# A change to a kernel

A Trainium2 kernel in raw Bass. Each change is traced through the code before it is run; then its result is given, and at the end why.

## The inputs

From the reference program:

~~~python
D_MODEL = 1024
BATCH = 1
SEQ = 1024
DEPTH = 1
N_Q_HEADS = 8
N_KV_HEADS = 2
HEAD_DIM = 64
WINDOW = 128
ATTN_BLOCK = WINDOW
ROPE_THETA = 10000.0
MLSTM_HEADS = 4
MLSTM_HEAD_DIM = 128
MLSTM_CHUNK = 64
CONV_WIDTH = 4
D_FF = -(-8 * D_MODEL // (3 * 256)) * 256
NORM_EPS = 1e-6
ATTN_Q_WIDTH = N_Q_HEADS * HEAD_DIM
ATTN_KV_WIDTH = N_KV_HEADS * HEAD_DIM
MLSTM_WIDTH = MLSTM_HEADS * MLSTM_HEAD_DIM
IN_SPLIT_SIZES = (ATTN_Q_WIDTH, ATTN_KV_WIDTH, ATTN_KV_WIDTH,
                  MLSTM_WIDTH, MLSTM_WIDTH, MLSTM_WIDTH, MLSTM_WIDTH,
                  MLSTM_HEADS, MLSTM_HEADS, D_MODEL, D_MODEL)
IN_WIDTH = sum(IN_SPLIT_SIZES)
RET_HEADS = 8
DSA_HEADS = 8
RET_WIDTH = RET_HEADS * HEAD_DIM
DSA_WIDTH = DSA_HEADS * HEAD_DIM
MIX_WIDTH = RET_WIDTH + DSA_WIDTH
IDX_HEADS = 8
IDX_DIM = 64
TOPK_MAX = 256
RET_CHUNK = 128
Q_BLOCK = 128
D_FF_2 = 2816
CONV_WIDTH_2 = 3
EPS = 1e-6
_drawn_inputs = setup_inputs
def setup_inputs(seed=0):
    out = dict(first_inputs(seed))
    for name, value in second_inputs(seed + 1).items():
        if name != "x":
            out[name + "_2"] = value
    return out
def setup_inputs(seed=0):
    import zlib
    import numpy as np
    out = dict(_drawn_inputs(seed))
    spreads = {}
    factors = {'conv_b': 8.0,
     'attn_sinks': 7.722,
     'mix_norm_post_2': 4.027,
     'ffn_norm_pre_2': 3.753,
     'ffn_norm_post_2': 5.511,
     'conv_b_2': 7.57}
    for name, (base, spread) in spreads.items():
        noise = np.random.default_rng([zlib.crc32(name.encode()), seed]).standard_normal(out[name].shape)
        drawn = base * np.exp(spread * noise) if base else spread * noise
        out[name] = __import__('jax').numpy.asarray(drawn.astype(out[name].dtype))
    for name, factor in factors.items():
        out[name] = (out[name] * factor).astype(out[name].dtype)
    return out
~~~

## The kernel

This version passes the check below. Parts that the changes do not touch are left out, as marked.

~~~python
import itertools
import numpy as np
from contextlib import ExitStack
import concourse.bass as bass
from concourse import mybir
F32 = mybir.dt.float32
R32 = mybir.dt.float32r
I32 = mybir.dt.int32
ALU = mybir.AluOpType
ACT = mybir.ActivationFunctionType
AX = mybir.AxisListType
P = 128
SEQ = 1024
D = 1024
TB = SEQ // P
# ... lines 16 to 19 left out
QH, KVH, HD = 8, 2, 64
# ... lines 21 to 29 left out
TOPK = 256
# ... lines 31 to 70 left out
    core.cursor = min(core.cursor, at)
# ... lines 72 to 92 left out
def in_chunks(eng, round_, chain=None, per=0):
# ... lines 94 to 104 left out
        self.core, self.nc, self.loads, self.rest = core, core.nc, loads, rest
# ... lines 106 to 144 left out
        nc, ps = self.nc, self.core.ps
# ... lines 146 to 169 left out
        nc, modc, ps, col = self.nc, self.modc, self.core.ps, self.col
        chain = Chain(dve, self.own)
# ... lines 172 to 257 left out
        self.core, self.wt, self.acc, self.modc, self.cst, self.col = core, wt, acc, modc, cst, col
# ... lines 259 to 332 left out
def rows_phase(core, stage, h, wv, chunks, cos, sin, cst, late=None):
    nc = core.nc
    with ExitStack() as scope:
# ... lines 336 to 346 left out
        width = [sum(b - a for a, b in ch["cols"]) for ch in chunks]
# ... lines 348 to 363 left out
        with nc.Block() as block:
            @block.sync
            def _(sp):
                def weights(c):
                    for k in range(KD):
# ... lines 369 to 371 left out
                        for a, b in chunks[c]["cols"]:
# ... lines 373 to 470 left out
            def _(act):
                def split(c):
                    for k in range(KD):
                        act.wait_ge(raw_got[k], 16 * sum(len(ch["cols"]) for ch in chunks[:c + 1]))
# ... lines 475 to 511 left out
        self.core, self.nc, self.cst, self.if_rows, self.b_i, self.b_f = core, core.nc, cst, if_rows, b_i, b_f
# ... lines 513 to 585 left out
def window_phase(core, at, h, wv, qT, kT, v, sink, yaT, taps, conv_bias, qkT, soT, gates_of, cst):
    nc, lay = core.nc, core.lay
    n_qk, n_o = 2 * MH, MH
    M, U = n_qk + n_o, 2 * TB
# ... lines 590 to 603 left out
    ps = lambda j: core.ps[:, 2 * j:2 * j + 2, :].rearrange("p b n -> p (b n)")
# ... lines 605 to 799 left out
def recurrent_phase(core, at, h, wv, wba, wbm, qT, kT, v, R, gcol, dec, yaT, soT, w_norm, ya, ym, mT, spill, next_w, cst):
    nc, lay = core.nc, core.lay
    E, KB = MD + 1, MH
    STEPS, EVERY, M = 2 * KD * KD, 12, 2 * KD
# ... lines 804 to 827 left out
    with nc.Block() as block:
# ... lines 829 to 866 left out
        def _(pool):
# ... lines 868 to 884 left out
            for st in range(STEPS):
# ... lines 886 to 898 left out
        def _(pe):
# ... lines 900 to 971 left out
            for st in range(STEPS):
# ... lines 973 to 1089 left out
        def _(act):
# ... lines 1091 to 1120 left out
            for st in range(STEPS):
# ... lines 1122 to 1144 left out
class Up:
    CONV, UNITS = 2, 2
    def __init__(self, core, at, h, wg, wu, spill, late, next_w, conv=None):
        self.core, self.nc, self.h, self.sources, self.spill, self.late, self.conv = core, core.nc, h, (wg, wu), spill, late, conv
# ... lines 1149 to 1219 left out
    def sp(self, sp):
# ... lines 1221 to 1227 left out
        def load(i, s):
            cols = bass.ds(i * (2 * P) + 2 * self.CONV * P, 2 * P)
            sp.dma_start(self.pairs_raw[:, s], self.sources[s][:, :, cols]).then_inc(self.pair_got[s], 16)
# ... lines 1231 to 1310 left out
        nc, core, h = self.nc, self.core, self.h
# ... lines 1312 to 1515 left out
        chain = Chain(dve, self.own)
# ... lines 1517 to 1529 left out
        def old(i, j, before=lambda: None):
# ... lines 1531 to 1626 left out
    def __init__(self, core, at, tile, kt, wv, gain, mix, x_dram, out_dram, cst, h=None, h_gain=None, h_shift=None, late_banks=(5, 7, 1, 3), first=(), acts=None, before=None):
        self.core, self.nc, self.tile, self.kt, self.wv, self.gain, self.mix = core, core.nc, tile, kt, wv, gain, mix
# ... lines 1629 to 1633 left out
        self.late_banks, self.first, self.acts, self.before = late_banks, first, acts, before
# ... lines 1635 to 1961 left out
        chain = Chain(pool, self.summed)
# ... lines 1963 to 2056 left out
    bank = lambda n: (0, 2, 1)[n % 3]
# ... lines 2058 to 2334 left out
                t, q = units[n]
                act.wait_ge(s_done, n + 1)
                if n >= 4:
                    act.wait_ge(added, n - 3)
                src = core.ps[:, 4 + 2 * (n % 2):6 + 2 * (n % 2), :].rearrange("p b n -> p (b n)")[:, 0:SPAN[t]]
                nc.scalar.activation(rel[n % 4][:, 0:SPAN[t]], src, ACT.Relu).then_inc(relu_done, 1)
            stage.scalar(act)
            closing.act(act, ahead)
            for t in range(4, TB):
                closing.new_square(act, t)
            act.wait_ge(small_got, 32)
            for k in range(KD):
                nc.scalar.activation(ws.hi[:, k, :], ws_raw[:, k, :], ACT.Copy).then_inc(ws_hi, 1)
            for t in range(4, TB):
                closing.scale_row_late(act, t)
            parts_high(2)
            copies(0)
            copies(1)
            keys_high(0)
            closing.shape(act, KD)
            closing.shape(act, KD + 1)
            copies(2)
            keys_high(1)
            for n in range(KD + 2, KD + 6):
                closing.shape(act, n)
            copies(3)
            closing.shape(act, KD + 6)
            keys_high(2)
            closing.shape(act, KD + 7)
            parts_out(2, 0)
            parts_out(2, 1)
            parts_high(3)
            keys_high(3)
            copies(4)
            copies(5)
            parts_out(3, 0)
            keys_high(4)
            copies(6)
            parts_out(3, 1)
            keys_high(5)
            copies(7)
            keys_high(6)
            keys_high(7)
            for n in range(len(units)):
                relu(n)
                if n < 4 * RH and n % RH == 2:
                    parts_high(4 + n // RH)
                if n < 4 * RH and n % RH in (4, 7):
                    parts_out(4 + n // RH, n % RH // 6)
        @block.gpsimd
        def _(pool):
            def parts_low(t):
                pool.wait_ge(q_hi, t - 1)
                nc.gpsimd.tensor_tensor(q_rows[:, :, 1, :], rr[:, t % 2, :].rearrange("p (h e) -> p h e", e=HD),
                                        q_rows[:, :, 0, :].bitcast(F32), ALU.subtract).then_inc(q_lo, 1)
            stage.gpsimd(pool)
            closing.pool(pool)
            closing.last_roots()
            for k in range(KD):
                pool.wait_ge(ws_hi, k + 1)
                nc.gpsimd.tensor_tensor(ws.lo[:, k, :], ws_raw[:, k, :], ws.hi[:, k, :].bitcast(F32), ALU.subtract).then_inc(ws_lo, 1)
            parts_low(2)
            for n in range(KD, 2 * KD):
                closing.high(pool, n)
            for t in range(3, TB):
                parts_low(t)
            pool.wait_ge(first_got, 16)
            split_tile(nc, pool, passed, first_hi, 1, first_raw[:, :, :], first_w[:, :, :], first_done)
            pool.wait_ge(first_done, 1)
SPAN = [(t + 1) * P for t in range(TB)]
AT = [sum(SPAN[:t]) for t in range(TB)]
PICKED = range(TOPK // P, TB)
NP_ = len(PICKED)
SUMMED = (NP_ - 3, NP_ - 2, NP_ - 1, NP_ - 4)
LONG, SHORT = range(NP_ - 3, NP_), range(NP_ - 3)
BITS = 31
TOP_STEPS = 15
mask_of = lambda masks, j: masks[:, AT[PICKED[j]] - AT[PICKED[0]]:AT[PICKED[j]] - AT[PICKED[0]] + SPAN[PICKED[j]]]
class TopK:
    def __init__(self, core, scope, bias, tops):
# ... lines 2415 to 2420 stand in the diff
        self.gt = core.sb(scope, "gt", [P, SEQ], mybir.dt.bfloat16)
        self.masked, self.counted, self.above, self.summed, self.chosen, self.joined, self.marked, self.signed, self.cut = (core.sem(n) for n in (
            "masked", "counted", "above", "summed", "chosen", "joined", "marked", "signed", "cut"))
    def rows(self, j):
        return self.bias[:, AT[PICKED[j]]:AT[PICKED[j]] + SPAN[PICKED[j]]]
    def span(self, a, j):
        return a[:, 0:SPAN[PICKED[j]]]
# ... lines 2428 to 2441 stand in the diff
    def cut_rows(self, act):
        for j in range(NP_):
            act.wait_ge(self.signed, j + 1)
            high = self.rows(j).bitcast(mybir.dt.bfloat16).rearrange("p (n two) -> p n two", two=2)[:, :, 1:2]
            self.nc.scalar.activation(mask_of(self.tops, j).unsqueeze(2), high, ACT.Copy).then_inc(self.cut, 1)
    def compared(self, j, n):
        return mask_of(self.tops, j) if n < TOP_STEPS else self.rows(j)
    def compare(self, dve, chain, n, group):
        nc, at, cols = self.nc, self.value(self.cand), slice(group.start, group.stop)
        if n == 0 and group is LONG:
            dve.wait_ge(self.cut, NP_)
        for j in SUMMED:
            if j in group:
                nc.vector.tensor_scalar(mask_of(self.masks, j), self.compared(j, n), at[:, j:j + 1], None, ALU.is_ge).then_inc(self.masked, 1)
        for j in group:
            if j not in SUMMED:
                chain.note(nc.vector.tensor_scalar(mask_of(self.masks, j), self.compared(j, n), at[:, j:j + 1], 0.0, ALU.is_ge, ALU.add,
                                                   accum_out=self.cnt[:, j:j + 1]))
        if n < BITS - 1:
            chain.note(nc.vector.tensor_scalar(self.later[:, cols], self.cand[:, cols], 1 << (BITS - 2 - n), None, ALU.bitwise_or))
    def count(self, act, n):
        for m, j in enumerate(SUMMED):
            act.wait_ge(self.masked, n * len(SUMMED) + (m + 1))
            if n or m:
                act.wait_ge(self.counted, n * len(SUMMED) + m)
            self.nc.scalar.activation(mask_of(self.masks, j), mask_of(self.masks, j), ACT.Copy,
                                      accum_out=self.cnt[:, j:j + 1]).then_inc(self.counted, 1)
    def decide(self, dve, chain, n, group):
# ... lines 2470 to 2476 stand in the diff
        nc, need = self.nc, self.need
        if j == 0:
            chain(nc.vector.tensor_tensor(need[:, :], self.value(self.cand), self.sign[:, :], ALU.mult))
        else:
            dve.wait_ge(self.marked, 2 * j)
        nc.vector.tensor_scalar(self.span(self.gt, j), self.rows(j), self.sign[:, j:j + 1], need[:, j:j + 1], ALU.mult, ALU.is_gt).then_inc(self.above, 1)
        chain(nc.vector.tensor_scalar(self.span(self.eq, j), self.rows(j), self.sign[:, j:j + 1], need[:, j:j + 1], ALU.mult, ALU.is_equal))
    def sum_above(self, act, j):
        act.wait_ge(self.above, j + 1)
        self.nc.scalar.activation(self.span(self.gt, j), self.span(self.gt, j), ACT.Copy, accum_out=self.cnt[:, j:j + 1]).then_inc(self.summed, 1)
    def add_up(self, dve, chain, j):
        e = self.span(self.eq, j)
        chain(self.nc.vector.tensor_tensor_scan(self.span(self.cum, j), e, e, 0.0, ALU.add, ALU.max))
    def choose(self, dve, chain, j):
        nc, e, c, cnt = self.nc, self.span(self.eq, j), self.span(self.cum, j), self.cnt[:, j:j + 1]
        dve.wait_ge(self.summed, j + 1)
        chain(nc.vector.tensor_scalar(cnt, cnt, -1.0, float(TOPK), ALU.mult, ALU.add))
        nc.vector.scalar_tensor_tensor(e, c, cnt, e, ALU.is_le, ALU.mult).then_inc(self.chosen, 1)
    def mark(self, pool, j):
        nc, e = self.nc, self.span(self.eq, j)
        pool.wait_ge(self.chosen, j + 1)
        nc.gpsimd.tensor_tensor(e, e, self.span(self.gt, j), ALU.add).then_inc(self.marked, 1)
        pool.wait_ge(self.marked, 2 * j + 1)
        nc.gpsimd.tensor_scalar(self.rows(j), e, -1.0, -NEG, ALU.add, ALU.mult).then_inc(self.marked, 1)
class Retention:
    def __init__(self, core, scope, mixT, qT, v_d, k_d, kr, vr, gr, sw, cst):
        self.core, self.nc, self.cst, self.mixT, self.qT = core, core.nc, cst, mixT, qT
        self.v_d, self.k_d, self.kr, self.vr, self.gr, self.sw = v_d, k_d, kr, vr, gr, sw
        self.kc, self.qx = core.sb(scope, "k_turned", [P, 4, P]), core.sb(scope, "q_decayed", [P, 4, P])
        self.sq, self.state = core.sb(scope, "square", [P, RH, HD]), core.sb(scope, "state", [P, 4, 2, HD])
        self.ms = core.sb(scope, "mean_sq", [P, 2, RH])
        self.kr_got, self.vr_got = ([core.sem(f"{n}{j}") for j in range(2)] for n in ("kr_got", "vr_got"))
        (self.kz_done, self.qx_done, self.s_done, self.s_out, self.st_ready, self.o_done, self.o_read,
         self.sq_done, self.sum_ready, self.root, self.rows_ready) = (core.sem(n) for n in (
            "kz_done", "qx_done", "s_done", "s_out", "st_ready", "o_done", "o_read", "sq_done", "sum_ready",
            "root", "rows_ready"))
        self.aged = core.sem("aged")
        self.heads = lambda a: a.rearrange("p (h e) -> p h e", e=HD)
    def pairs(self, h):
        return slice(HD * (h % 2), HD * (h % 2) + HD)
    def load(self, sp, r, spilled):
        if r >= 2:
            sp.wait_ge(self.o_done, r - 1)
        sp.wait_ge(spilled[r % 2], 16 * (r // 2 + 1))
        sp.dma_start(self.kr[:, r % 2, :], self.k_d[0, r * P:(r + 1) * P, :]).then_inc(self.kr_got[r % 2], 16)
        sp.wait_ge(spilled[r % 2], 16 * ((TB + r) // 2 + 1))
        sp.dma_start(self.vr[:, r % 2, :], self.v_d[0, r * P:(r + 1) * P, :]).then_inc(self.vr_got[r % 2], 16)
    def turn_keys(self, pe, r):
        pe.wait_ge(self.kr_got[r % 2], 16 * (r // 2 + 1))
        for j in range(4):
            last = self.nc.tensor.transpose(self.core.ps[:, 3, j * P:(j + 1) * P], self.kr[:, r % 2, j * P:(j + 1) * P], self.cst["ident"])
        return last
    def scores(self, pe, r, turn_out, keys_at):
        pe.wait_ge(turn_out, keys_at + 1)
        if r:
            pe.wait_ge(self.s_out, r)
        for h in range(RH):
            last = self.nc.tensor.matmul(self.core.ps[:, 4 + h % 2, h // 2 * P:(h // 2 + 1) * P], self.kc[self.pairs(h), h // 2, :],
                                         self.qT[self.pairs(h), r // 4, h // 2, r % 4 * P:(r % 4 + 1) * P], start=True, stop=True)
        last.then_inc(self.s_done, 1)
    def outputs(self, pe, r):
        nc, ps, vr = self.nc, self.core.ps, self.heads(self.vr[:, r % 2, :])
        pe.wait_ge(self.kz_done, r + 1)
        pe.wait_ge(self.vr_got[r % 2], 16 * (r // 2 + 1))
        pe.wait_ge(self.st_ready, r + 1)
        if r:
            pe.wait_ge(self.o_read, r)
        for h in range(RH):
            nc.tensor.matmul(ps[self.pairs(h), 7, h // 2 * HD:(h // 2 + 1) * HD], self.heads(self.kr[:, r % 2, :])[:, h, :], vr[:, h, :],
                             start=True, stop=True)
        pe.wait_ge(self.s_out, r + 1)
        pe.wait_ge(self.qx_done, r + 1)
        for j in range(4):
            nc.tensor.matmul(ps[:, 6, j * P:(j + 1) * P], self.qx[:, j, :], self.state[:, j, :, :], start=True, stop=False)
            for a in range(2):
                last = nc.tensor.matmul(ps[:, 6, j * P + a * HD:j * P + (a + 1) * HD], self.sw[:, a, j, :], vr[:, 2 * j + a, :],
                                        start=False, stop=bool(a))
        last.then_inc(self.o_done, 1)
    def turn_outputs(self, pe, r):
        pe.wait_ge(self.rows_ready, r + 1)
# ... lines 2557 to 2614 left out
Q_, K_, V_, G_, A_ = range(5)
STEPS = [max(n - 1, 0) for n in range(4 * TB)] + [BITS] * 11
# ... lines 2617 to 2619 left out
        self.core, self.nc, self.q_tiles, self.k_parts, self.av, self.bias, self.attT, self.cst = core, core.nc, q_tiles, k_parts, av, bias, attT, cst
# ... lines 2621 to 2687 left out
        bank = self.score_bank(u)
# ... lines 2689 to 2737 left out
def spread_phase(core, h, wv, cos, sin, cst, bias, retention_of, spill, q_rows, q_tiles, tops, sparse_of, first_w, next_w, next_raw, next_first):
# ... lines 2739 to 2743 left out
    with ExitStack() as scope:
# ... lines 2745 to 2750 left out
        bank = lambda n: n % 3 if n < A_ * TB else n % 2
# ... lines 2752 to 2759 left out
        for t in range(TB):
            turns += [(K_, t)] + ([(G_, t - 3)] if t >= 3 else [])
        turns += [(G_, TB - 3), (G_, TB - 2), (G_, TB - 1)]
        place = {what: n for n, what in enumerate(turns)}
        roped, rows_no = [0], [0]
        for c, t in items:
            roped.append(roped[-1] + (c in (Q_, K_, A_)))
            rows_no.append(rows_no[-1] + (c != G_))
# ... lines 2768 to 2786 left out
        with nc.Block() as block:
            @block.sync
            def _(sp):
# ... lines 2790 to 2796 left out
                for n in range(N + 1):
# ... lines 2798 to 2807 left out
                    if (c, t) == (V_, 5) or c == G_ and 0 < t < TB - 1:
# ... lines 2809 to 2819 left out
            def _(pe):
# ... lines 2821 to 2876 left out
                def bank_free(n):
                    last = n - 3 if items[n][0] != A_ else n - 2
                    if n >= 3:
                        if items[last][0] in (V_, G_):
# ... lines 2881 to 2887 left out
                for n, (c, t) in enumerate(items):
# ... lines 2889 to 2893 left out
                    if c == G_ and t == 0:
# ... lines 2895 to 2902 left out
                    elif c == G_ and t == 1:
                        ret.outputs(pe, 0)
                        ret.scores(pe, 1, turn_out, place[K_, 1])
                    elif c == G_:
# ... lines 2907 to 2909 left out
                        if t >= 3:
                            turn_free((G_, t - 3))
# ... lines 2912 to 2917 left out
                    elif c == A_:
# ... lines 2919 to 2923 left out
                        if t < 3:
                            turn_free((G_, TB - 3 + t))
# ... lines 2926 to 2959 left out
            def _(dve):
# ... lines 2961 to 2980 left out
                def beside(n):
                    if n and items[n - 1][0] in (Q_, K_, A_):
                        rope(n - 1)
                    elif n and items[n - 1][0] == G_:
                        ret.gated(dve, chain, items[n - 1][1], act_read, TB + items[n - 1][1] + 1)
                for n in range(N + 1):
                    for at, s in enumerate(range(STEPS[n], STEPS[n + 1])):
# ... lines 2988 to 2999 left out
                    if STEPS[n] == STEPS[n + 1]:
                        beside(n)
                    if n < N and items[n][0] == G_:
                        ret.decay(dve, items[n][1])
                    r = n - 1 - G_ * TB
# ... lines 3005 to 3010 left out
                    if j in range(NP_):
# ... lines 3012 to 3014 left out
                    if j in range(NP_):
# ... lines 3016 to 3018 left out
                    if j == -1:
                        dve.wait_ge(turned, place[G_, TB - 3] + 1)
                    if j + 1 in range(NP_):
# ... lines 3022 to 3028 left out
            def _(pool):
# ... lines 3030 to 3048 left out
                lows(G_)
# ... lines 3050 to 3057 left out
                for t in range(TB):
                    n = A_ * TB + t + 1
                    if t in range(NP_):
# ... lines 3061 to 3065 left out
                pool.wait_ge(top.marked, 2 * NP_)
# ... lines 3067 to 3070 left out
            def _(act):
# ... lines 3072 to 3095 left out
                def gates(n):
                    t = items[n][1]
                    product(act, n)
                    if t >= 3:
                        act.wait_ge(turned, place[G_, t - 3] + 1)
# ... lines 3101 to 3103 left out
                for n in range(N):
                    c, t = items[n]
                    if c == G_:
# ... lines 3107 to 3109 left out
                        if t >= 3:
                            turn_done((G_, t - 3))
# ... lines 3112 to 3114 left out
                    elif c == A_ and t < 3:
                        turn_done((G_, TB - 3 + t))
# ... lines 3117 to 3121 left out
                    if (c, t) == (G_, TB - 1):
                        gates(n)
                    for s in range(STEPS[n], STEPS[n + 1]):
# ... lines 3125 to 3134 left out
                    if c == G_ and t < TB - 1:
# ... lines 3136 to 3151 left out
                    if j in range(NP_):
# ... lines 3153 to 3175 left out
def block_kernel(nc, dram, out, const_names, ret_names):
# ... lines 3177 to 3181 left out
    with ExitStack() as ctx:
        core = Core(nc, dram)
        core.ps = ctx.enter_context(nc.psum_tensor("psum", [P, 8, 512], F32))
# ... lines 3185 to 3189 left out
        cols = core.sb(ctx, "cols", [P, wide_of(small_layouts())])
# ... lines 3191 to 3197 left out
        by_name = views(cols, small_layouts())
# ... lines 3199 to 3206 left out
        opening = Opening(core, dict(x=(FREE + 98, FREE + 120), xT=(FREE + 36.5, FREE + 16), wt=H + 32, acc=FREE),
                          [(pos[:, :], dram["pos"]), (cols[:, :], dram["cols"]), (consts[:, 0:early], dram["consts"][:, 0:early]),
# ... lines 3209 to 3213 left out
        rows_phase(core, opening, h, w_in, [
            dict(cols=[(OFF_KV, OFF_MQK), (OFF_IF, OFF_GA)],
# ... lines 3216 to 3219 left out
            dict(cols=[(OFF_QA, OFF_KV)], ropes=[(0, QH, whole)], turned=4, out=lambda t: qT[:, :, blk(t)]),
            dict(cols=[(OFF_MV, OFF_MO)], copies=[(0, 4 * MD, lambda t: v_rows[:, t, :, 0:MD], ACT.Copy, 1.0)]),
# ... lines 3222 to 3227 left out
        window_phase(core, dict(raw=FREE + 98, w=w_tiles, y=FREE + 106, sc=FREE + 114, pr=FREE + 122, pT=FREE + 130, mask=FREE + 32.5), h, w_in,
                     qT, kT, v, sink, yaT, col("conv_w"), col("conv_b"), qkT, soT,
                     lambda: Gates(core, [FREE + a for a in (122, 126, 130, 32.5, 62, 61.25)], if_rows, bif[:, 0:1], bif[:, 1:2], cst,
                                   lane, R, gcol, dec, v_rows[:, :, :, MD:MD + 1]), cst)
# ... lines 3232 to 3234 left out
        recurrent_phase(core, dict(raw=FREE + 98, w=w_tiles, wb_raw=FREE + 32.5, wb=FREE + 52.5, sg=(FREE + 62, FREE + 134.25), work=FREE + 122, sq=FREE + 52.5),
                        h, w_in, tile_of(dram["w_branch_attn"]), tile_of(dram["w_branch_mlstm"]), qkT[:, 0:4, :], qkT[:, 4:8, :], v_rows, R, gcol, dec,
                        yaT, soT, col("mlstm_norm_w"), lambda k, tok: Pair(yaT_hi[k][:, tok], yaT_lo[:, k, tok]),
                        lambda k, tok: Pair(ymT_hi[:, k, tok], ymT_lo[:, k, tok]), mT,
                        nc.dram_tensor("gates_kept", [2 * KD, P, HALF], F32, kind="Internal").ap(), tile_of(dram["w_out"])[:, 0, :], cst)
# ... lines 3240 to 3325 left out
def kernel(**inputs):
# ... lines 3327 to 3335 left out
    arrays["cols"] = _np.concatenate([given[n].reshape(-1, 128).T for n, _ in small_layouts()], axis=1)
# ... lines 3337 to 3346 left out
~~~

## The check

Each version is built for the chip and then run in the instruction-level simulator with its race detector on. The run must end, and the outputs must be finite and agree with the reference within bounds. A version can fail by a data race, a semaphore race, a deadlock, NaN or inf, wrong values, a read of memory that it has not written, or a refusal by the build. The simulator fills memory that was never written with NaN and refuses most reads of bytes that still belong to an earlier tile.

## Change 1, to the kernel above

~~~diff
--- before.py
+++ after.py
@@ -2415,6 +2415,7 @@
         self.core, self.nc, self.bias, self.tops = core, core.nc, bias, tops
         self.cand, self.later, self.fell = (core.sb(scope, n, [P, NP_], I32) for n in ("cand", "later", "fell"))
         self.sign, self.cnt, self.need = (core.sb(scope, n, [P, NP_]) for n in ("sign", "cnt", "need"))
+        self.bar = core.ps[:, 7, 4 * HD:4 * HD + NP_]
         at = core.cursor
         self.masks = core.sb(scope, "masks", [P, sum(SPAN[t] for t in PICKED)], mybir.dt.bfloat16)
         self.eq, self.cum = (core.lay(at / 1024 + 4 * n, name, [P, SEQ]) for n, name in enumerate(("eq", "cum")))
@@ -2428,14 +2429,14 @@
     def value(self, a):
         return a[:, :].bitcast(F32)
     def begin(self, dve, chain):
-        nc, sign, cnt, need = self.nc, self.sign, self.cnt, self.need
+        nc, sign, cnt, bar = self.nc, self.sign, self.cnt, self.bar
         chain(nc.vector.memset(self.cand[:, :], 1 << (BITS - 1)))
         for j in range(NP_):
             chain(nc.vector.tensor_scalar(self.span(self.gt, j), self.rows(j), 0.0, 0.0, ALU.is_ge, ALU.add, accum_out=cnt[:, j:j + 1]))
         chain(nc.vector.tensor_scalar(sign[:, :], cnt[:, :], TOPK - 0.5, None, ALU.is_ge))
         for j in range(NP_):
             other = float(SPAN[PICKED[j]] - TOPK + 0.5)
-            chain(nc.vector.tensor_scalar(need[:, j:j + 1], sign[:, j:j + 1], TOPK - 0.5 - other, other, ALU.mult, ALU.add))
+            chain(nc.vector.tensor_scalar(bar[:, j:j + 1], sign[:, j:j + 1], TOPK - 0.5 - other, other, ALU.mult, ALU.add))
         chain(nc.vector.tensor_scalar(sign[:, :], sign[:, :], 2.0, -1.0, ALU.mult, ALU.add))
         for j in range(NP_):
             nc.vector.tensor_scalar(self.rows(j), self.rows(j), sign[:, j:j + 1], None, ALU.mult).then_inc(self.signed, 1)
@@ -2470,7 +2471,7 @@
         nc, cols = self.nc, slice(group.start, group.stop)
         dve.wait_ge(chain.sem, chain.base + chain.k)
         dve.wait_ge(self.counted, n * len(SUMMED) + (len(LONG) if group is LONG else len(SUMMED)))
-        chain(nc.vector.tensor_tensor(self.fell[:, cols], self.cnt[:, cols], self.need[:, cols], ALU.is_lt))
+        chain(nc.vector.tensor_tensor(self.fell[:, cols], self.cnt[:, cols], self.bar[:, cols], ALU.is_lt))
         chain(nc.vector.scalar_tensor_tensor(self.cand[:, cols], self.fell[:, cols], BITS - 1 - n, (self.later if n < BITS - 1 else self.cand)[:, cols],
                                              ALU.logical_shift_left, ALU.bitwise_xor))
     def above_at(self, dve, chain, j):
~~~

### Trace

1. The diff, in order.
- `TopK.__init__` adds `self.bar = core.ps[:, 7, 4 * HD:4 * HD + NP_]`. This is a PSUM view in bank 7, all 128 partitions, fp32 columns 256 to 261, since `PICKED = range(2, 8)` gives NP_ = 6.
- `begin` unpacks `bar` instead of `need` and writes six threshold columns into `bar`.
- `decide` reads `self.bar[:, cols]` where it read `self.need[:, cols]`.
- No semaphore, wait or loop count changes.

2. Names and first writes. `begin` no longer uses `need` after the hunk. The method with `ALU.mult` into `need[:, :]` writes all six columns at `j == 0` through its own `self.need`, before its comparisons use them. Columns 0..5 of `bar` are written by the `begin` loop, j = 0..5, each inside `chain(...)`. `decide` reads LONG as 3:6 and SHORT as 0:3, all written. No unwritten read appears.

3. Operand legality. `core.ps` is `[P, 8, 512]` F32, so `bar` is `[128, 6]` and starts at byte 1024 of a 2 KiB bank, 4-byte aligned. The VectorE write is fp32. `decide` has `cnt` in SBUF and `bar` in PSUM: one PSUM input, which the Trainium skill's PSUM page permits. `fell` goes to SBUF. The values 255.5 and `SPAN - TOPK + 0.5` stay exact. The build has no printed ground to refuse it.

4. Do bytes get overwritten? `Retention.outputs` writes `ps[self.pairs(h), 7, h // 2 * HD:(h // 2 + 1) * HD]`. h = 0: partitions 0..63, columns 0..63. h = 3: partitions 64..127, columns 64..127. h = 7: partitions 64..127, columns 192..255. Column 256 is the first one free. `start=True` clears the bits over the whole bank and those quadrants, but not the data, so `bar` keeps its numbers. On bytes alone the placement holds.

5. Is the bank shared in time? The PSUM page states that a TensorE write and a VectorE read in one bank and quadrant at once collide even at disjoint columns. Every even h touches quadrants 0 and 1, every odd h quadrants 2 and 3. `bar` spans all four, so partition separation does not help.

6. When are the decides? `STEPS[n] = max(n - 1, 0)` for n < 32, then 31. Trips: n = 0 and n = 1 go from 0 to 0, no step for n = 0; n = 1 runs step 0; n = 16 runs step 15; n = 25 runs step 24; n = 31 runs step 30, from `STEPS[31] = 30` to `STEPS[32] = 31`. G_ is 3, so G_ items are n = 24..31. Steps 23..30 therefore fall in the very items in which retention runs. On PE, `elif c == G_ and t == 1:` calls `ret.outputs(pe, 0)` at n = 25. Early steps, before n = 24, meet no printed bank-7 write.

7. Does a wait separate them at n = 25? The bank-7 matmuls of r = 0 wait on `kz_done >= 1`, `vr_got[0] >= 16` and `st_ready >= 1`; `o_read` is skipped for r = 0. The dve loop issues `ret.decay(dve, items[n][1])` at the end of the n = 24 trip, then enters step 24. The bodies that raise `kz_done` and `st_ready` are left out, but by name they announce decayed keys and state for chunk r, not the end of a TopK step. On the other side `decide` waits for its chain and for `counted`, `n * len(SUMMED) + ...` : 24 * 4 + 3 = 99 for LONG and 100 for SHORT. `counted` comes from ScalarE copies in SBUF. Neither wait mentions `o_done` or any PE increment.

8. Could later chunks be separated by `o_read`? For r = 1, `pe.wait_ge(self.o_read, 1)` orders PE behind a read of chunk 0's output. That read belongs to a previous chunk; the following decide in the next dve trip is still unguarded against PE's eight bank-7 matmuls. An unseen line could order one trip through VectorE's own work, but seven or eight trips with two decides each offer this pairing.

9. Did the old code have the access? `need` was SBUF, so VectorE touched bank 7 only for retention's result. The printed protocol ends PE work with `last.then_inc(self.o_done, 1)` and holds the next writes with `st_ready` and `o_read`: ownership passes as a whole. The new read enters outside that handover.

10. Remaining places. Waits are all unchanged, so no new deadlock or semaphore race arises. The last decide at n = 31 precedes the A_ items, and `need` is recomputed afterwards. Bank use of the earlier phase ends before this block.

11. Weighing. Bytes, values, shapes and legality hold. The fault met first is the VectorE read of `bar` in bank 7 during steps 24..30 with PE's retention matmuls in the same bank and quadrants, unordered by any printed wait. The forecast is a PSUM bank conflict; the remaining doubt lies in the omitted lines that raise `kz_done` and `st_ready`.

Verdict before the run: it fails with a data race (chance of passing: 17 in 100).

### Result

The version failed with a data race.

~~~text
PsumBankConflict: PSUM bank conflict (core 0): PE WRITE(psum) and the earlier DVE READ(psum) both use PSUM bank 7, partitions 0-31, and nothing orders them: the earlier instruction is DVE instruction #1650 and engine PE is only synchronized with DVE instructions through #1634.
Prior Instruction I-17040 : DVE TensorTensor wait:S[counted_497]>=95 out=[dt.int32@sb_fell_488_13526_set+3:[[6, 128], [1, 3]]] in=[dt.float32@sb_cnt_490_13528_set+3:[[6, 128], [1, 3]], dt.float32@psum_set+3843:[[4096, 128], [1, 3]]] op=AluOpType.is_lt  update:S[own_566]++1
Current Instruction I-14451 :  PE Matmult wait:S[st_ready_523]>=1 out=[dt.float32@psum_set+3584:[[4096, 64], [1, 64]]] in=[dt.float32@sb_v_rows2_467_13505_set:[[1024, 128], [1, 64]], dt.float32@sb_k_rows_466_13504_set:[[1024, 128], [1, 64]]] start_tensor_calc=True stop_tensor_calc=True tile_size=(128, 64) tile_position=(0, 0) 
~~~

## Trying a fix

Steps 5 to 8 found it: the matmul waiting on `st_ready_523` writes `psum_set+3584`; DVE #1650, `counted_497>=95`, is step 23's LONG `decide` reading `bar` at `+3843`. `bar` must leave retention's bank; `gt`, idle from `begin` to `above_at`, holds it in SBUF without growth.

~~~diff
--- before.py
+++ after.py
@@ -2416,9 +2416,9 @@
         self.cand, self.later, self.fell = (core.sb(scope, n, [P, NP_], I32) for n in ("cand", "later", "fell"))
         self.sign, self.cnt, self.need = (core.sb(scope, n, [P, NP_]) for n in ("sign", "cnt", "need"))
-        self.bar = core.ps[:, 7, 4 * HD:4 * HD + NP_]
         at = core.cursor
         self.masks = core.sb(scope, "masks", [P, sum(SPAN[t] for t in PICKED)], mybir.dt.bfloat16)
         self.eq, self.cum = (core.lay(at / 1024 + 4 * n, name, [P, SEQ]) for n, name in enumerate(("eq", "cum")))
-        self.gt = core.sb(scope, "gt", [P, SEQ], mybir.dt.bfloat16)
+        held = core.sb(scope, "gt", [P, SEQ // 2])
+        self.gt, self.bar = held[:, :].bitcast(mybir.dt.bfloat16), held[:, 0:NP_]
         self.masked, self.counted, self.above, self.summed, self.chosen, self.joined, self.marked, self.signed, self.cut = (core.sem(n) for n in (
             "masked", "counted", "above", "summed", "chosen", "joined", "marked", "signed", "cut"))
~~~

With `bar` in SBUF, `decide` touches no PSUM bank. The allocation stays 2048 bytes per partition. `begin` finishes its `gt` writes through the chain before it fills `bar`, and the last `decide` is chained before `above_at` refills `gt`. The `bitcast` goes in the direction `cut_rows` already uses. The risk is a left-out line that uses `gt` as a tensor or lends its bytes between those points; that is unlikely. Chance of passing: 88 in 100.

The patched version failed with a data race.

~~~text
RaceCondition: Single-core race (core 0)
WRITE(sb_gate_rows2_470_13508) without proper synchronization with prior op READ(sb_gt_495_13533) which is DVE instruction #1685, but this WRITE is only synchronized with DVE instructions through #1677.
Prior Instruction I-17107 : DVE TensorTensor wait:S[counted_497]>=103 out=[dt.int32@sb_fell_488_13526_set+3:[[6, 128], [1, 3]]] in=[dt.float32@sb_cnt_490_13528_set+3:[[6, 128], [1, 3]], dt.float32@sb_gt_495_13533_set+3:[[512, 128], [1, 3]]] op=AluOpType.is_lt  update:S[own_566]++1
Current Instruction I-18579 : ACT Activation wait:S[gemm_done_560]>=24 out=[dt.float32@sb_gate_rows2_470_13508_set:[[512, 128], [1, 512]]] in=[dt.float32@psum_set+1024:[[4096, 128], [1, 512]], 0, 1, 0] func=ActivationFunctionType.Silu  update:S[act_read_562]++1
~~~

### A second try, on top of the first

The run shows the bank conflict gone, but the patch fell short: `gt` is not idle during the steps. The message has ScalarE's Silu writing all 512 columns of `sb_gate_rows2_470`, which shares bytes with `sb_gt_495`, without ordering behind DVE #1685. Its `counted_497>=103` is 25 * 4 + 3, the LONG `decide` of step 25, reading `bar`. Gate rows thus likely borrow `gt` until `above_at`. A repair needs late thresholds where no retention tile lies. `need` is such a place: it is written again only by `above_at(0)`. Bank 7 stays sound while retention is absent, so `bar` returns there, is copied to `need` in `begin`, and serves steps 0 to 14; later steps read the copy. A new tile might move the tight layout.

~~~diff
--- before.py
+++ after.py
@@ -2419,6 +2419,6 @@
         self.masks = core.sb(scope, "masks", [P, sum(SPAN[t] for t in PICKED)], mybir.dt.bfloat16)
         self.eq, self.cum = (core.lay(at / 1024 + 4 * n, name, [P, SEQ]) for n, name in enumerate(("eq", "cum")))
-        held = core.sb(scope, "gt", [P, SEQ // 2])
-        self.gt, self.bar = held[:, :].bitcast(mybir.dt.bfloat16), held[:, 0:NP_]
+        self.gt = core.sb(scope, "gt", [P, SEQ], mybir.dt.bfloat16)
+        self.bar = core.ps[:, 7, 4 * HD:4 * HD + NP_]
         self.masked, self.counted, self.above, self.summed, self.chosen, self.joined, self.marked, self.signed, self.cut = (core.sem(n) for n in (
             "masked", "counted", "above", "summed", "chosen", "joined", "marked", "signed", "cut"))
@@ -2438,4 +2438,5 @@
             other = float(SPAN[PICKED[j]] - TOPK + 0.5)
             chain(nc.vector.tensor_scalar(bar[:, j:j + 1], sign[:, j:j + 1], TOPK - 0.5 - other, other, ALU.mult, ALU.add))
+        chain(nc.vector.tensor_copy(self.need[:, :], bar[:, :]))
         chain(nc.vector.tensor_scalar(sign[:, :], sign[:, :], 2.0, -1.0, ALU.mult, ALU.add))
         for j in range(NP_):
@@ -2472,5 +2473,6 @@
         dve.wait_ge(chain.sem, chain.base + chain.k)
         dve.wait_ge(self.counted, n * len(SUMMED) + (len(LONG) if group is LONG else len(SUMMED)))
-        chain(nc.vector.tensor_tensor(self.fell[:, cols], self.cnt[:, cols], self.bar[:, cols], ALU.is_lt))
+        floor = self.bar if n < TOP_STEPS else self.need
+        chain(nc.vector.tensor_tensor(self.fell[:, cols], self.cnt[:, cols], floor[:, cols], ALU.is_lt))
         chain(nc.vector.scalar_tensor_tensor(self.cand[:, cols], self.fell[:, cols], BITS - 1 - n, (self.later if n < BITS - 1 else self.cand)[:, cols],
                                              ALU.logical_shift_left, ALU.bitwise_xor))
~~~

Step 14, the last to read `bar`, runs at items 15 and 16, before any gate item, and the first message already had PE ordered through DVE #1634, in the step before step 23. Reads from step 15 on stay in `need`, as in the passing kernel. The copy is exact and allocates nothing. The new risk is one more chained instruction, should a left-out wait count the chain absolutely. Chance of passing: 90 in 100.

The patched version passed the check.

The run confirms both reports gone: `bar` serves steps 0 to 14 and `need` steps 15 to 30. It does not show the latest safe cutoff, and the patched version was not run on a chip. That PE keeps out of bank 7 through step 14, or is ordered against `bar` there, rests on left-out lines and on this run. The patch cures the fault by moving the late reads, and adds no wait between PE and VectorE. It gives up the PSUM operand for 16 of 31 steps, and `need` again holds the thresholds from `begin` on. The first try's "idle from `begin` to `above_at`" was a guess at left-out lines, and false: gate rows share bytes with `gt`.

## Why change 1 failed

The deciding rule is the Trainium skill's PSUM page: guard by bank × quadrant, not by address. The page measures error 1004, wrong reader data and disjoint columns colliding, so on a chip the run could end with that error, and `decide` could read wrong thresholds, whenever the two accesses overlap in time. Before the change `need` lay in SBUF, so these comparisons touched no PSUM bank and needed no order against PE.

The first try then met a second rule. A tile whose own methods leave it unused is not free memory: another tile may hold the same bytes, and every write to the bytes of the held values must be ordered before the held values are written or after their last read. A wait around the Silu alone would not do, because its write replaces thresholds that later steps still read. `need` passes this test, as the first kernel kept its thresholds there through all the steps.

The trace in hindsight. Step 5 with step 6 decided it: disjoint columns still share bank and quadrants, and steps 23..30 lie in the G_ items. The recounts of `STEPS`, of 99 and 100, and of columns 256 to 261 hold.

Step 7 works the step-24 decide, while the reported read is one step earlier. Step 11's "during steps 24..30" starts too late and leaves that read out; step 6's 23..30 covers it.

The message settles step 7's doubt about `kz_done` and `st_ready`: PE is ordered behind DVE only through #1634. Step 8's view of later chunks, step 9's "VectorE touched bank 7 only for retention's result" and step 10's "Bank use of the earlier phase ends before this block" rest on left-out lines. The patched version, which passes, still writes bank 7 in `begin` and reads it through step 14; conflicts of later chunks were not run to a report.

To carry over. When a small operand moves from SBUF into spare columns of a PSUM bank, list every other engine's access to that bank and quadrant over the operand's whole life and on either side of it, and find the wait, chain of waits or draining barrier that orders each one against the operand's own reads and writes; free columns alone do not protect it. Of any SBUF tile that is to lend its bytes, ask which other tile lies there and when that tile is written.
